# A change to a kernel

A Trainium2 kernel in raw Bass. Each change is traced through the code before it is run; then its result is given, and at the end why.

## The inputs

From the reference program:

~~~python
D_MODEL = 1024
BATCH = 1
SEQ = 2048
DEPTH = 1
N_MIXERS = 4
BLOCK = 128
EPS = 1e-6
SB_HEADS = 16
SB_HEAD_DIM = D_MODEL // SB_HEADS
SB_WIDTH = SB_HEADS * SB_HEAD_DIM
GM_WIDTH = 2 * D_MODEL
GM_CHUNK = 128
GM_GROUPS = 16
CV_WIDTH = 2 * D_MODEL
CV_KERNEL = 31
FX_HEADS = 16
FX_HEAD_DIM = D_MODEL // FX_HEADS
FX_WIDTH = FX_HEADS * FX_HEAD_DIM
kernel_name = "hybrid_sb_gmlp_conv_fox_trunk"
_drawn_inputs = setup_inputs
def setup_inputs(seed: int = 0) -> dict:
    key = jax.random.key(seed)
    ks = iter(jax.random.split(key, 32))
    nA, nB, nC, nD = _layer_counts()
    f32 = jnp.float32
    def nrm(shape, scale):
        return jax.random.normal(next(ks), shape, f32) * scale
    def gain(n, width):
        return 1.0 + nrm((n, width), 0.02)
    d_in = D_MODEL ** -0.5
    return {
        "x": nrm((BATCH, SEQ, D_MODEL), 1.0),
        "a_norm": gain(nA, D_MODEL),
        "a_w_in": nrm((nA, D_MODEL, 4 * SB_WIDTH), d_in),
        "a_w_out": nrm((nA, SB_WIDTH, D_MODEL), SB_WIDTH ** -0.5),
        "b_norm": gain(nB, D_MODEL),
        "b_w_in": nrm((nB, D_MODEL, 3 * GM_WIDTH), d_in),
        "b_v_ln_g": gain(nB, GM_WIDTH),
        "b_v_ln_b": nrm((nB, GM_WIDTH), 0.02),
        "b_w_s": nrm((nB, GM_GROUPS, GM_CHUNK, GM_CHUNK), GM_CHUNK ** -0.5),
        "b_b_s": 1.0 + nrm((nB, GM_GROUPS, GM_CHUNK), 0.1),
        "b_w_out": nrm((nB, GM_WIDTH, D_MODEL), GM_WIDTH ** -0.5),
        "c_norm": gain(nC, D_MODEL),
        "c_w_in": nrm((nC, D_MODEL, 3 * CV_WIDTH), d_in),
        "c_conv_w": nrm((nC, CV_KERNEL, CV_WIDTH), CV_KERNEL ** -0.5),
        "c_conv_b": nrm((nC, CV_WIDTH), 0.02),
        "c_ln_g": gain(nC, CV_WIDTH),
        "c_ln_b": nrm((nC, CV_WIDTH), 0.02),
        "c_w_out": nrm((nC, CV_WIDTH, D_MODEL), CV_WIDTH ** -0.5),
        "d_norm": gain(nD, D_MODEL),
        "d_w_in": nrm((nD, D_MODEL, 4 * FX_WIDTH + FX_HEADS), d_in),
        "d_b_f": 3.0 + nrm((nD, FX_HEADS), 0.5),
        "d_w_out": nrm((nD, FX_WIDTH, D_MODEL), FX_WIDTH ** -0.5),
        "final_norm": 1.0 + nrm((D_MODEL,), 0.02),
    }
def setup_inputs(seed=0):
    import zlib
    import numpy as np
    out = dict(_drawn_inputs(seed))
    spreads = {}
    factors = {'a_norm': 4.658, 'final_norm': 2.825}
    for name, (base, spread) in spreads.items():
        noise = np.random.default_rng([zlib.crc32(name.encode()), seed]).standard_normal(out[name].shape)
        drawn = base * np.exp(spread * noise) if base else spread * noise
        out[name] = __import__('jax').numpy.asarray(drawn.astype(out[name].dtype))
    for name, factor in factors.items():
        out[name] = (out[name] * factor).astype(out[name].dtype)
    return out
~~~

## The kernel

This version passes the check below. Parts that the changes do not touch are left out, as marked.

~~~python
import concourse.bass as bass
from concourse import mybir
from contextlib import ExitStack
F32 = mybir.dt.float32
F32R = mybir.dt.float32r
BF16 = mybir.dt.bfloat16
ALU = mybir.AluOpType
ACT = mybir.ActivationFunctionType
P = 128
S = 2048
D = 1024
H = 16
DH = D // H
KT = D // P
NB = S // P
CH = 512
NC = S // CH
CB = CH // P
EPS = 1e-6
Z_SCALE = DH ** -0.5
HD = D // 2
HH = H // 2
GB = 2
GT = GB * P
SCRATCH = 1024
KB = 1024
AT_IDENT = SCRATCH + 128
AT_HT_HI = AT_IDENT + 512
AT_HT_LO = AT_HT_HI + 64 * KB
BASE = AT_HT_LO + 64 * KB
AT_W = [(BASE + 8 * KB * b, BASE + 8 * KB * b + 4 * KB) for b in range(2)]
AT_Y = BASE + 16 * KB
AT_Q = [BASE + 86 * KB, BASE + 92 * KB]
AT_U = BASE + 32 * KB
AT_RT = BASE + 56 * KB
AT_DV = BASE + 72 * KB
AT_PAIR = BASE + 80 * KB
AT_OST = BASE + 82 * KB
AT_A = BASE + 84 * KB
AT_B = BASE + 85 * KB
AT_MASK = BASE + 88 * KB
AT_VT = BASE + 90 * KB
AT_SMALL = AT_VT + 512
AT_WV = [(BASE, BASE + 16 * KB), (BASE + 32 * KB, BASE + 48 * KB)]
AT_XT = [BASE + 64 * KB, BASE + 68 * KB, BASE + 72 * KB]
AT_XROW = [BASE + 76 * KB, BASE + 84 * KB]
AT_VST = BASE + 80 * KB
AT_JUNK = BASE + 92 * KB
AT_VFIRST = AT_U + 16 * KB
AT_WSTAGE = [(BASE + a * KB, BASE + b * KB) for a, b in ((16, 24), (20, 28), (84, 76))]
RW = len(AT_WSTAGE)
AT_WO_HI = AT_HT_HI
AT_WO_LO = AT_HT_LO
AT_SLOT = [(AT_HT_HI + 32 * KB, AT_HT_HI + 40 * KB, AT_HT_LO + 32 * KB),
           (AT_HT_HI + 48 * KB, AT_HT_HI + 56 * KB, AT_HT_LO + 48 * KB)]
AT_SLOT += [(BASE + at * KB, BASE + (at + 8) * KB, BASE + (at + 16) * KB) for at in (0, 24, 48)]
AT_XAGAIN = [AT_HT_LO + 40 * KB, AT_HT_LO + 44 * KB, BASE + 72 * KB, BASE + 76 * KB]
AT_NORM_ROW = AT_HT_LO + 56 * KB
AT_JUNK2 = AT_HT_LO + 60 * KB
AT_STAT2 = AT_HT_LO + 62 * KB
def place(nc, name, shape, dt, offset):
    return nc.alloc_sbuf_tensor_at(name, shape, dt, offset=offset)
def as_f32(ap):
    return ap.bitcast(F32)
QPM = 3 * KT
LAST_G = KT - 2
def column_tiles():
    tiles = []
    for i in range(KT):
        tiles += [("k", i), ("q", i)]
        if i >= 2:
            tiles.append(("g", i - 2))
    return tiles + [("g", i) for i in range(LAST_G, KT)]
# ... lines 74 to 82 left out
    first, last = number["g", LAST_G], number["g", KT - 1]
    order += [(first, 2), (first, 0), (last, 2), (last, 0), (first, 1), (last, 1), (first, 3), (last, 3)]
    return [(t, 2 * c + f) for t, c in order for f in range(2)]
TILES = column_tiles()
GROUPS = projection_groups()
NT = len(TILES)
NG = len(GROUPS)
GROUP_OF = {(TILES[t][0], TILES[t][1], c // 2): g for g, (t, c) in enumerate(GROUPS)}
FIRST_G = [min(g for g, (t, _) in enumerate(GROUPS) if t == n) for n in range(NT)]
FINAL_G = [max(g for g, (t, _) in enumerate(GROUPS) if t == n) for n in range(NT)]
def high_stores(g):
    return sum(16 for t, _ in GROUPS[:g + 1] if TILES[t][0] != "g")
def low_stores(g):
    return 16 * (g + 1)
GATES_STORED = low_stores(NG - 1)
def column_tile_index(tile):
    kind, pair = tile
    return {"q": 0, "k": KT, "g": 2 * KT}[kind] + pair
STEPS = [(h, c, j, r) for h in range(H) for c in range(NC) for j in range(c, NC) for r in range(CB)]
HS = len(STEPS) // H
NS = len(STEPS)
PAIR = 2
NU = NS // CB
LEAD = 2
RU, RO = 3, 1
HALF = P // 2
GW = CH // 2
LEAD_SCORES = LEAD * CB
TURN_AFTER = 4
WARM = 9
BEFORE = 10
def groups_of_slots():
    slots, g, s = {}, BEFORE, -LEAD
    while g < NG:
        two = s < 0 or s % (HS // CB) == 0 or s % (4 * HS // CB) == 2 * HS // CB + 4
        slots[s] = list(range(g, min(g + (2 if two else 1), NG)))
        g, s = g + len(slots[s]), s + 1
    return slots
SLOT_GROUPS = groups_of_slots()
DONE = [-LEAD_SCORES - 1] * BEFORE + [CB * n + CB - 1 for n in sorted(SLOT_GROUPS) for _ in SLOT_GROUPS[n]]
LOAD_W = {DONE[FINAL_G[t - 2]] + 1: t for t in range(2, NT)}
HI_W = {n + 5: t for n, t in LOAD_W.items()}
PARTS = 4
WO_FROM = [DONE[GROUP_OF["g", KT - 1, c]] + 1 for c in range(2)]
WO_AT = {WO_FROM[k // (KT // 2)] + k % (KT // 2): k for k in range(KT)}
WO_HIGH_AT = {n + 6: k for n, k in WO_AT.items()}
def each_head(offsets):
    return {max(HS * h + at, -LEAD_SCORES): (h, j) for h in range(H) for j, at in enumerate(offsets) if h or j > 1}
PAIR_LOAD = each_head((-36, -24, -14, -2))
PAIR_DIF = each_head((-32, -20, -12, 0))
PAIR_HI = each_head((-28, -18, -6, 2))
PAIR_LO = each_head((-26, -16, -4, 4))
TG = S // GT
OUTM = GB * 2 * QPM
RG = len(AT_SLOT)
RX = len(AT_XAGAIN)
SHORT_FROM = DONE[GROUP_OF["g", KT - 1, 2]] + 1
LAST_K_FROM = NS - HS + 4 * CB + 3
REST_FROM = DONE[NG - 1] + 1
PIECE = 2
PIECES = KT // PIECE
PIECE_STEP = [SHORT_FROM + 8, SHORT_FROM + 11, SHORT_FROM + 14, LAST_K_FROM + 4] + [REST_FROM + at for at in (6, 7, 8, 10)]
LAST_PIECE_STEP = PIECE_STEP[-1] + 8
SUM_AT = {n: i for i, n in enumerate(PIECE_STEP)}
GATE_AT = {n + 4: i for i, n in enumerate(PIECE_STEP)}
HIGH_AT = {n + 8: i for i, n in enumerate(PIECE_STEP)}
OUT_SLOT = NU - 2
LAST_SLOT = LAST_PIECE_STEP // CB
def score_cols(m):
    _, c, j, r = STEPS[m]
    return r * P if j == c else 0
def sigma_block(m):
    _, c, j, r = STEPS[m]
    return CB - 1 - r if j == c else r
def turn_width(m):
    _, c, j, _ = STEPS[m]
    return (sigma_block(m) + 1) * P if j == c else CH
def chunk_end(u):
    h, c, j, _ = STEPS[CB * u]
    return NC * h + c if j == NC - 1 else None
def blocks_before(m):
    return turn_width(m - 1) // P if m % PAIR else 0
def blocks_of_pair(p):
    return (turn_width(PAIR * p) + turn_width(PAIR * p + 1)) // P
def inside(u):
    return 0 <= u < NU
CHAIN = 5
def rms_chain(nc, dve, chain, count, mean_sq, root, recip, tmp):
    def link(ins):
        nonlocal count
        ins.then_inc(chain, 1)
        count = count + 1
        dve.wait_ge(chain, count)
# ... lines 176 to 181 left out
def all_stages(nc, x, xT, a_norm, w_v, w_qkg, w_out, wo_low_parts, v_dram, qk_hi, qk_lo, g_dram, o_hi, o_lo,
                         final_norm, out):
    with ExitStack() as ctx:
        def sem(name):
            return ctx.enter_context(nc.semaphore(name))
        def sems(name, count):
            return [sem(f"{name}{n}") for n in range(count)]
# ... lines 189 to 216 left out
        u_t = [[place(nc, f"u{n}_{r}", [P, CH], F32, AT_U + 2 * KB * (CB * n + r)) for r in range(CB)] for n in range(RU)]
# ... lines 218 to 238 left out
        def pb(name):
            return ctx.enter_context(nc.psum_tensor(name, [P, CH], F32))
        z_ps = [pb(f"z_ps{n}") for n in range(3)]
        turn_ps = [ctx.enter_context(nc.psum_tensor(f"turn_ps{n}", [P, 2, CH], F32)) for n in range(2)]
        t_ps = [turn_ps[n // 2][:, n % 2, :] for n in range(4)]
        o_ps = pb("o_ps")
        p_ps = z_ps[1:]
# ... lines 246 to 287 left out
        s_plo = sem("made_lo_ready")
        s_k = sems("k_chunk_loaded", NC)
        s_q = sems("q_chunk_loaded", 2)
        s_const = sem("constants_ready")
        s_z = sem("scores_ready")
        s_u = sem("u_ready")
# ... lines 294 to 336 left out
        LAST = NB - 1
        LAST_PARTS = [slice(0, CH), slice(CH, CH + CH // 2), slice(CH + CH // 2, D)]
        def block_of(s):
            return s // CB, slice((s % CB) * P, (s % CB + 1) * P)
        def piece_ks(i):
            k = i % PIECES * PIECE
            return slice(k, k + PIECE)
        def y_banks(n):
            return y_ps[max(n - 1, 0) % len(y_ps)]
        last_banks = y_banks(LAST) + [y_banks(LAST - 3)[0]]
        def half(f):
            return slice(f * KT // 2, (f + 1) * KT // 2)
        def quarter(q):
            return slice(2 * q, 2 * q + 2)
        def loads_of_xT(n):
            return n // 3 + (1 if n % 3 == 2 else 0)
        def v_stored(eng, v):
            eng.wait_ge(s_vout[v % 2], sum(32 if n % NB else 16 for n in range(v % 2, v + 1, 2)))
        def turned(p):
            return turn_ps[p % 2][:, :, 0:blocks_of_pair(p) * HALF].rearrange("p half (t n) -> p half t n", n=HALF)
        def by_halves(tile, p):
            return tile[:, 0:blocks_of_pair(p) * P].rearrange("p (t half n) -> p half t n", half=2, n=HALF)
        def bank_of(g):
            if g < BEFORE:
                return p_ps[g % 2]
            return p_ps[SLOT_GROUPS[DONE[g] // CB].index(g)]
        def dv_free(eng, h, j):
            if h and j < NC - 1:
                eng.wait_ge(s_dvused, (NC - 1) * (h - 1) + j + 1)
            if h and j == NC - 1:
                eng.wait_ge(s_o, NC * h)
        with nc.Block() as block:
            @block.sync
            def _(sp):
                def load_x(s):
                    if s >= 2:
                        sp.wait_ge(s_sumsq, s - 1)
                    sp.dma_start(xrow[s % 2][:], x[s * P:(s + 1) * P, :]).then_inc(s_x[s % 2], 16)
                def load_xT(n):
                    if n >= 3:
                        sp.wait_ge(s_hlo, n - 2)
                    sp.dma_start(xt[n % 3][:], xT[n % NB]).then_inc(s_xT[n % 3], 16)
                def load_first(b, q):
                    sp.dma_start(xt[b][:, quarter(q), :], xT[b][:, quarter(q), :]).then_inc(s_xTq[b][q], 16)
                def load_wv_first(k):
                    sp.dma_start(wv_raw[0][:, k, :], w_v[0, :, k, :]).then_inc(s_wvraw[0][k], 16)
                def load_wv_second(q):
                    sp.dma_start(wv_raw[1][:, quarter(q), :], w_v[1, :, quarter(q), :]).then_inc(s_wvraw[1][q], 16)
                def load_pair(h, j):
                    d = NC * h + j
                    if d:
                        sp.wait_ge(s_dlo, d)
                    blocks = slice(j * CB, (j + 1) * CB)
                    sp.dma_start(va[:], v_dram[h, 0:P, blocks, :]).then_inc(s_va, 16)
                    sp.dma_start(vb[:], v_dram[h, 1:P + 1, blocks, :]).then_inc(s_va, 16)
                def load_w(t):
                    if t >= 2:
                        sp.wait_ge(s_p, FINAL_G[t - 2] + 1)
                    sp.dma_start(w_raw[t % 2][:], w_qkg[column_tile_index(TILES[t])]).then_inc(s_wraw[t % 2], 16)
                def load_out_weight(k):
                    if k == 0:
                        sp.wait_ge(s_sumsq, NB)
                    if k >= RW:
                        sp.wait_ge(s_wost[k % RW], 16 * (k // RW))
                    sp.dma_start(stage_raw[k % RW][:], w_out[k * P:(k + 1) * P, :]).then_inc(s_woraw[k % RW], 16)
                def store_out_weight(k):
                    rows = slice(k * P, (k + 1) * P)
                    sp.wait_ge(s_wolo, k + 1)
                    sp.dma_start(wo_low_parts[rows, :], as_f32(stage_lo[k % RW][:])).then_inc(s_wost[k % RW], 16)
                def out_weights_stored(k):
                    for n in range(RW):
                        sp.wait_ge(s_wost[n], 16 * len(range(n, k + 1, RW)))
                def load_k(h, j):
                    sp.wait_ge(s_ghi, high_stores(GROUP_OF["k", h // 2, j]))
                    sp.wait_ge(s_gst, low_stores(GROUP_OF["k", h // 2, j]))
                    if h:
                        sp.wait_ge(s_z, STEPS.index((h - 1, j, j, CB - 1)) + 1)
                    rows, cols = slice(D + h * DH, D + (h + 1) * DH), slice(j * CH, (j + 1) * CH)
                    for tile, src in ((k_hi, qk_hi), (k_lo, qk_lo)):
                        sp.dma_start(as_f32(tile[0:HALF, cols]), src[rows, cols]).then_inc(s_k[j], 16)
                        sp.dma_start(as_f32(tile[HALF:P, cols]), src[rows, cols]).then_inc(s_k[j], 16)
                def load_q(h, c):
                    sp.wait_ge(s_ghi, high_stores(GROUP_OF["q", h // 2, c]))
                    sp.wait_ge(s_gst, low_stores(GROUP_OF["q", h // 2, c]))
                    before = (h, c - 2) if c >= 2 else (h - 1, c + 2)
                    if before[0] >= 0:
                        sp.wait_ge(s_z, STEPS.index((*before, NC - 1, CB - 1)) + 1)
                    rows, cols = slice(h * DH, (h + 1) * DH), slice(c * CH, (c + 1) * CH)
                    for tile, src in ((q_hi, qk_hi), (q_lo, qk_lo)):
                        blocks = src[rows, cols].rearrange("p (i two t) -> p two i t", two=PAIR, t=P)
                        for odd in range(PAIR):
                            here = as_f32(tile[c % 2][odd * HALF:(odd + 1) * HALF, :]).rearrange("p (i t) -> p i t", t=P)
                            sp.dma_start(here, blocks[:, odd]).then_inc(s_q[c % 2], 16)
                def chunk_stored(c):
                    sp.wait_ge(s_oout[c % RO], 32 * ((NC * (H - 1) + c) // RO + 1))
                def load_group(t, k, loaded):
                    rows, cols = slice(k.start * P, k.stop * P), slice(t * GT, (t + 1) * GT)
                    for tile, src in ((oa, o_hi), (ob, o_lo), (gt, g_dram)):
                        sp.dma_start(tile[t % RG][:, k, :], src[rows, cols].rearrange("(k p) t -> p k t", p=P)).then_inc(loaded, 16)
                def load_xy(b):
                    if b >= RX:
                        sp.wait_ge(s_stored[b % RX], 16 * (b // RX))
                    sp.dma_start(xy[b % RX][:], x[b * P:(b + 1) * P, :]).then_inc(s_xy[b % RX], 16)
                load_wv_first(0)
                sp.dma_start(norm_col[:], a_norm).then_inc(s_norm, 16)
                load_first(0, 0)
                load_wv_first(1)
                load_first(1, 0)
                for q in range(1, KT // 2):
                    load_wv_first(2 * q)
                    load_first(0, q)
# ... lines 448 to 487 left out
                for n in range(-LEAD_SCORES, NS):
# ... lines 489 to 513 left out
                    if n in WO_AT:
# ... lines 515 to 517 left out
                        rows = slice(k * P, (k + 1) * P)
                        sp.dma_start(wo_raw[:, k, :], w_out[rows, :]).then_inc(s_woagain[k], 16)
                        sp.dma_start(as_f32(wo_lo[:, k, :]), wo_low_parts[rows, :]).then_inc(s_wolow, 16)
                    if n == SHORT_FROM:
                        sp.wait_ge(s_p, GROUP_OF["g", KT - 1, 2] + 1)
# ... lines 523 to 536 left out
                    if n == NS - 2:
                        sp.wait_ge(s_z, NS)
                        sp.wait_ge(s_gst, GATES_STORED)
                        chunk_stored(1)
                        load_group(2, slice(0, KT), s_in[2])
                    if n == NS - 1:
                        sp.wait_ge(s_t, NS // PAIR)
                        load_group(3, slice(0, KT), s_in[3])
                sp.wait_ge(s_o, H * NC)
# ... lines 546 to 563 left out
            def _(pool):
# ... lines 565 to 572 left out
                def weight_normed(t, ks):
                    if ks.start == 0:
                        pool.wait_ge(s_wraw[t % 2], 16 * (t // 2 + 1))
                    for k in ks:
                        last = nc.gpsimd.tensor_scalar(w_raw[t % 2][:, k, :], w_raw[t % 2][:, k, :], norm_col[:, k:k + 1], None, ALU.mult)
                    if ks.stop == KT:
                        last.then_inc(s_wnormed, 1)
                def weight_lo(t, ks):
                    if ks.start == 0:
                        pool.wait_ge(s_whi, t + 1)
                    for k in ks:
                        last = nc.gpsimd.tensor_tensor(w_lo[t % 2][:, k, :], w_raw[t % 2][:, k, :],
                                                       as_f32(w_hi[t % 2][:, k, :]), ALU.subtract)
                    if ks.stop == KT:
                        last.then_inc(s_wlo, 1)
                def dif(h, j):
                    d = NC * h + j
                    pool.wait_ge(s_va, 32 * (d + 1))
                    nc.gpsimd.tensor_tensor(va[:], vb[:], va[:], ALU.subtract).then_inc(s_dif, 1)
                def dv_low(h, j):
                    d = NC * h + j
                    pool.wait_ge(s_dhi, d + 1)
                    blocks = slice(j * CB, (j + 1) * CB)
                    nc.gpsimd.tensor_tensor(dv_head[:, blocks, DH:P], va[:], as_f32(dv_head[:, blocks, 0:DH]),
                                            ALU.subtract).then_inc(s_dlo, 1)
# ... lines 598 to 617 left out
            def _(pe):
                def turn_scale(s):
                    c, tok = block_of(s)
                    pe.wait_ge(s_chain, CHAIN * (s + 1))
                    nc.tensor.transpose(row_ps[c][:, tok], scale[:, s:s + 1].to_broadcast([P, P]), ident[:]).then_inc(s_row, 1)
                def products(v, ks):
                    f, (c, tok) = v // NB, block_of(v % NB)
                    for k in ks:
                        for n, (a, b) in enumerate(((hT_hi, wv_hi[f]), (hT_hi, wv_lo[f]), (hT_lo, wv_hi[f]))):
                            last = nc.tensor.matmul(v_ps[v % len(v_ps)][:], a[:, c, k, tok], b[:, k, :],
                                                    start=(k == 0 and n == 0), stop=(k == KT - 1 and n == 2))
                    return last
                pe.wait_ge(s_ident, 2)
                for _ in range(WARM):
                    nc.tensor.matmul(z_ps[0][:, 0:P], ident[:], ident[:], start=True, stop=True)
                for q in range(KT // 2):
                    for v in range(2):
                        if q == KT // 2 - 1:
                            pe.wait_ge(s_hlo, v + 1)
                        else:
                            pe.wait_ge(s_qlo, 2 * q + v + 1)
                        for k in range(2 * q, 2 * q + 2):
                            if v == 0:
                                pe.wait_ge(s_wvlo, k + 1)
                            last = products(v, [k])
                        if q == KT // 2 - 1:
                            last.then_inc(s_v, 1)
                for v in range(2, 2 * NB):
                    if v == 2:
# ... lines 647 to 653 left out
                    products(v, range(KT // 2))
                    if TURN_AFTER <= v < NB + TURN_AFTER:
                        turn_scale(v - TURN_AFTER)
                    if v == 2:
                        pe.wait_ge(s_hlo, v + 1)
                    products(v, range(KT // 2, KT)).then_inc(s_v, 1)
                def project(g):
                    t, c = GROUPS[g]
                    cols = slice(c % 2 * GW, (c % 2 + 1) * GW)
                    if g == FIRST_G[t]:
                        pe.wait_ge(s_wlo, t + 1)
                    if t < 2:
                        pe.wait_ge(s_hlo, NB + (c // 2 + 1) * CB)
                    for n in range(QPM):
                        k, (a, b) = n // 3, ((w_hi, hT_hi), (w_hi, hT_lo), (w_lo, hT_hi))[n % 3]
                        last = nc.tensor.matmul(bank_of(g)[:, 0:GW], a[t % 2][:, k, :], b[:, c // 2, k, cols],
                                                start=(n == 0), stop=(n == QPM - 1))
                    last.then_inc(s_p, 1)
                def scores(m, banks):
                    _, c, j, r = STEPS[m]
                    tau = slice(r // PAIR * P, (r // PAIR + 1) * P)
                    for n, (a, b) in enumerate(((q_hi, k_hi), (q_lo, k_hi), (q_hi, k_lo))):
                        for odd in range(PAIR):
                            rows = slice(odd * HALF, (odd + 1) * HALF)
                            lo = score_cols(m + odd)
                            sig = slice(j * CH + lo, (j + 1) * CH)
                            last = nc.tensor.matmul(banks[odd][:, 0:CH - lo], a[c % 2][rows, tau], b[rows, sig],
                                                    start=(n == 0), stop=(n == 2))
                            if n == 2:
                                last.then_inc(s_z, 1)
                def scores_first(u):
                    h, c, j, _ = STEPS[CB * u]
                    if c == 0:
                        pe.wait_ge(s_k[j], 64 * (h + 1))
                    if j == c:
                        pe.wait_ge(s_q[c % 2], 64 * (2 * h + c // 2 + 1))
                    if u:
                        pe.wait_ge(s_u, CB * u)
                    pe.wait_ge(s_plo, SLOT_GROUPS[u - LEAD - 1][0] + 1 if u else BEFORE)
                    scores(CB * u, z_ps[0:2])
                def scores_second(u):
                    pe.wait_ge(s_u, CB * u + 1)
                    if u:
                        pe.wait_ge(s_plo, SLOT_GROUPS[u - LEAD - 1][-1] + 1)
                    scores(CB * u + PAIR, (z_ps[2], z_ps[0]))
                def turns(p):
                    for m in range(PAIR * p, PAIR * p + PAIR):
                        _, c, j, _ = STEPS[m]
                        r = sigma_block(m)
                        for t in range(turn_width(m) // P):
                            lo = t * P if j == c else 0
                            at = (blocks_before(m) + t) * HALF
                            for half in range(2):
                                rows = slice(half * HALF, (half + 1) * HALF)
                                last = nc.tensor.transpose(turn_ps[p % 2][:, half, at:at + HALF],
                                                           u_t[m // CB % RU][t][rows, r * P - lo:(r + 1) * P - lo], ident[rows, rows])
                    last.then_inc(s_t, 1)
                def weigh(m):
                    h, c, j, r = STEPS[m]
                    w = turn_width(m)
                    if c == 0 and r == 0:
                        pe.wait_ge(s_dlo, NC * h + j + 1)
                    begin, end = j == c and r == 0, j == NC - 1 and r == CB - 1
                    if begin and NC * h + c:
                        pe.wait_ge(s_ost, NC * h + c)
                    p = m // PAIR
                    if m % PAIR == 0:
                        pe.wait_ge(s_lo, p + 1)
                    here = slice(blocks_before(m) * P, blocks_before(m) * P + w)
                    weights = dv_head[:, j * CB + sigma_block(m), :]
                    nc.tensor.matmul(o_ps[:, 0:w], weights, rt_hi[p % 2][:, here], start=begin, stop=False)
                    last = nc.tensor.matmul(o_ps[:, 0:w], weights, rt_lo[p % 2][:, here], start=False, stop=end)
                    if end:
                        last.then_inc(s_o, 1)
                    elif j == c and r == CB - 1:
                        last.then_inc(s_dvused, 1)
                def put_out(start, stop):
                    for i in range(start, stop):
                        t, half, m = i // OUTM, i // QPM, i % QPM
                        n, f, k = half // 2, half % 2, m // 3
                        if i == 0:
                            pe.wait_ge(s_woparts, KT)
                            pe.wait_ge(s_wolow, 16 * KT)
                            pe.wait_ge(s_plo, NG)
                            pe.wait_ge(s_u, NS)
                        if half == 0 and m % (3 * PIECE) == 0:
                            pe.wait_ge(s_plow, k // PIECE + 1)
                        if i == OUTM:
                            pe.wait_ge(s_plow, 2 * PIECES)
                        if t >= 2 and i % OUTM == 0:
                            pe.wait_ge(s_mlo, t - 1)
                        if m == 0 and n == 1:
                            pe.wait_ge(s_res, f + 1)
                        if m == 0 and n == len(y_ps):
                            pe.wait_ge(s_ost, H * NC)
                        if m == 0 and n >= len(y_ps) + 1:
                            pe.wait_ge(s_res, 2 * (n - len(y_ps)) + f + 1)
                        a, b = ((m_hi, wo_hi), (m_hi, wo_lo), (m_lo, wo_hi))[m % 3]
                        tok = slice(n % GB * P, (n % GB + 1) * P)
                        last = nc.tensor.matmul(y_banks(n)[f][:], a[t % RG][:, k, tok], b[:, k, f * CH:(f + 1) * CH],
                                                start=(m == 0), stop=(m == QPM - 1))
                        if m == QPM - 1:
                            last.then_inc(s_y, 1)
                for g in range(BEFORE):
                    if g < 2:
                        pe.wait_ge(s_vst, 2 * NB)
                    else:
                        pe.wait_ge(s_plo, g - 1)
                    project(g)
                pe.wait_ge(s_vfirst, 16)
                for k in range(KT):
                    last = nc.tensor.transpose(t_ps[3][:, k * NB:(k + 1) * NB], v_first[:, k * P:(k + 1) * P], ident[0:NB, 0:NB])
                last.then_inc(s_vturned, 1)
                for s in range(-LEAD, NU):
                    if inside(s + LEAD):
                        scores_first(s + LEAD)
                    if s == 0:
                        pe.wait_ge(s_vT, 1)
                    if inside(s):
                        pe.wait_ge(s_r, CB * s + CB)
                        turns(2 * s)
                        turns(2 * s + 1)
                    if inside(s + LEAD):
                        scores_second(s + LEAD)
                    for n, g in enumerate(SLOT_GROUPS.get(s, [])):
                        if inside(s + LEAD):
                            pe.wait_ge(s_u, CB * (s + LEAD) + 2 + n)
                        project(g)
                    if s >= OUT_SLOT:
                        put_out((s - OUT_SLOT) * QPM, (s - OUT_SLOT + 1) * QPM)
                    if inside(s):
                        for m in range(CB * s, CB * s + CB):
                            weigh(m)
                put_out((NU - OUT_SLOT) * QPM, TG * OUTM - QPM)
                pe.wait_ge(s_res, 2 * (LAST - 3) + 2)
                for cols, bank in zip(LAST_PARTS[1:], last_banks[1:]):
                    for k in range(KT):
                        for n, (a, b) in enumerate(((m_hi, wo_hi), (m_hi, wo_lo), (m_lo, wo_hi))):
                            last = nc.tensor.matmul(bank[:, 0:cols.stop - cols.start],
                                                    a[(TG - 1) % RG][:, k, (GB - 1) * P:GB * P], b[:, k, cols],
                                                    start=(k == 0 and n == 0), stop=(k == KT - 1 and n == 2))
                    last.then_inc(s_y, 1)
            @block.scalar
            def _(act):
                def square(s):
                    act.wait_ge(s_x[s % 2], 16 * (s // 2 + 1))
                    if s:
                        act.wait_ge(s_sumsq, s)
                    nc.scalar.activation(junk[:], xrow[s % 2][:], ACT.Square, accum_out=stat[:, s, 0:1]).then_inc(s_sumsq, 1)
                def root(s):
                    act.wait_ge(s_mean, s + 1)
                    nc.scalar.activation(stat[:, s, 2:3], stat[:, s, 1:2], ACT.Sqrt).then_inc(s_root, 1)
                def h_hi(n):
                    c, tok = block_of(n % NB)
                    if n < NB:
                        act.wait_ge(s_xT[n % 3], 16 * loads_of_xT(n))
                    else:
                        act.wait_ge(s_scaled, n - NB + 1)
                        act.wait_ge(s_v, n + 1)
                    nc.scalar.activation(hT_hi[:, c, :, tok], xt[n % 3][:], ACT.Copy).then_inc(s_hhi, 1)
                def first_hi(b, q):
                    c, tok = block_of(b)
                    act.wait_ge(s_xTq[b][q], 16)
                    nc.scalar.activation(hT_hi[:, c, quarter(q), tok], xt[b][:, quarter(q), :],
                                         ACT.Copy).then_inc(s_hhi if q == KT // 2 - 1 else s_qhi, 1)
                def third_hi(f):
                    c, tok = block_of(2)
                    act.wait_ge(s_xThalf if f == 0 else s_xT[2], 16)
                    nc.scalar.activation(hT_hi[:, c, half(f), tok], xt[2][:, half(f), :],
                                         ACT.Copy).then_inc(s_halfhi if f == 0 else s_hhi, 1)
                def wv_high(f, k):
                    act.wait_ge(s_wvraw[f][k if f == 0 else k // 2], 16)
                    nc.scalar.activation(wv_hi[f][:, k, :], wv_raw[f][:, k, :], ACT.Copy, scale=norm_col[:, k:k + 1]).then_inc(s_wvhi, 1)
                def empty_v(v):
# ... lines 828 to 834 left out
                    heads = slice(f * HH, (f + 1) * HH)
                    rows = vst[v % 2][:].rearrange("p (h n) -> p h n", h=HH)
                    act.dma_start(v_dram[heads, 0:P, t, :].rearrange("h p n -> p h n"), rows).then_inc(s_vout[v % 2], 16)
                    if t:
                        act.dma_start(v_dram[heads, P:P + 1, t - 1, :].rearrange("h p n -> p h n"), rows[0:1]).then_inc(s_vout[v % 2], 16)
                def dv_hi(h, j):
                    d = NC * h + j
                    act.wait_ge(s_dif, d + 1)
                    dv_free(act, h, j)
                    nc.scalar.activation(dv_head[:, j * CB:(j + 1) * CB, 0:DH], va[:], ACT.Copy).then_inc(s_dhi, 1)
                def weight_hi(t):
                    act.wait_ge(s_wnormed, t + 1)
                    nc.scalar.activation(w_hi[t % 2][:], w_raw[t % 2][:], ACT.Copy).then_inc(s_whi, 1)
                def made_high(g):
                    kind = TILES[GROUPS[g][0]][0]
                    act.wait_ge(s_p, g + 1)
                    if g:
                        act.wait_ge(s_plo, g)
                        act.wait_ge(s_ghi, high_stores(g - 1))
                    if kind == "g":
                        nc.scalar.activation(as_f32(made_hi[:]), bank_of(g)[:, 0:GW], ACT.Sigmoid).then_inc(s_phi, 1)
                    else:
                        nc.scalar.activation(made_hi[:], bank_of(g)[:, 0:GW], ACT.Copy).then_inc(s_phi, 1)
                def made_place(g):
                    t, c = GROUPS[g]
                    kind, pair = TILES[t]
                    row = pair * P + (D if kind == "k" else 0)
                    return kind, slice(row, row + P), slice(c * GW, (c + 1) * GW)
                def store_high(g):
                    kind, rows, cols = made_place(g)
                    if kind != "g":
                        act.wait_ge(s_phi, g + 1)
                        act.dma_start(qk_hi[rows, cols], as_f32(made_hi[:])).then_inc(s_ghi, 16)
                def store_low(g):
                    kind, rows, cols = made_place(g)
                    act.wait_ge(s_plo, g + 1)
                    act.dma_start((g_dram if kind == "g" else qk_lo)[rows, cols], as_f32(made_lo[:])).then_inc(s_gst, 16)
                def out_weight_hi(k):
                    act.wait_ge(s_woraw[k % RW], 16 * (k // RW + 1))
                    nc.scalar.activation(stage_hi[k % RW][:], stage_raw[k % RW][:], ACT.Copy).then_inc(s_wohi, 1)
                def out_weight_high(k):
                    act.wait_ge(s_woagain[k], 16)
                    nc.scalar.activation(wo_hi[:, k, :], wo_raw[:, k, :], ACT.Copy).then_inc(s_woparts, 1)
                def stick(m):
                    w = CH - score_cols(m)
                    r = m % CB
                    act.wait_ge(s_z, m + 1)
                    nc.scalar.activation(u_t[(m // CB) % RU][r][:, 0:w], z_ps[r % 3][:, 0:w],
                                         ACT.Sigmoid, scale=-Z_SCALE).then_inc(s_u, 1)
                def hi(p):
                    act.wait_ge(s_t, p + 1)
                    nc.scalar.activation(by_halves(rt_hi[p % 2][:], p), turned(p), ACT.Copy).then_inc(s_hi, 1)
                def empty(e):
                    act.wait_ge(s_o, e + 1)
                    if e >= RO:
                        act.wait_ge(s_oout[e % RO], 32 * (e // RO))
                    nc.scalar.activation(o_st[e % RO][:], o_ps[:], ACT.Copy).then_inc(s_ost, 1)
                def store_o(e):
                    h, c = e // NC, e % NC
                    rows, cols = slice(h * DH, (h + 1) * DH), slice(c * CH, (c + 1) * CH)
                    act.wait_ge(s_ost, e + 1)
                    act.dma_start(o_hi[rows, cols], o_st[e % RO][0:DH, :]).then_inc(s_oout[e % RO], 16)
                    act.dma_start(o_lo[rows, cols], o_st[e % RO][DH:P, :]).then_inc(s_oout[e % RO], 16)
                def piece_start(i):
                    t, k = i // PIECES, piece_ks(i)
                    act.wait_ge(s_psum, i + 1)
                    for j in range(k.start, k.stop):
                        for b in range(GB):
                            part = oa[t][:, j, b * P:(b + 1) * P]
                            first = t * GB + b
                            last = nc.scalar.activation(part, part, ACT.Identity, bias=vT[:, j, first:first + 1])
                    last.then_inc(s_pstart, 1)
                def piece_high(i):
                    t, k = i // PIECES, piece_ks(i)
                    act.wait_ge(s_pgated, i + 1)
                    nc.scalar.activation(m_hi[t][:, k, :], oa[t][:, k, :], ACT.Copy).then_inc(s_phigh, 1)
                def gated_high(t):
                    act.wait_ge(s_gated, t - 1)
                    nc.scalar.activation(m_hi[t % RG][:], oa[t % RG][:], ACT.Copy).then_inc(s_mhi, 1)
                def y_root(n):
                    act.wait_ge(s_ymean, n + 1)
                    nc.scalar.activation(stat2[:, n % RX, 2:3], stat2[:, n % RX, 1:2], ACT.Sqrt).then_inc(s_yroot, 1)
                def finish(n):
                    act.wait_ge(s_res, 2 * n + 2)
                    if n:
                        act.wait_ge(s_ysq, n)
                    nc.scalar.activation(junk2[:], xy[n % RX][:], ACT.Square, accum_out=stat2[:, n % RX, 0:1]).then_inc(s_ysq, 1)
                    y_root(n)
                    act.wait_ge(s_out, n + 1)
                    act.dma_start(out[n * P:(n + 1) * P, :], xy[n % RX][:]).then_inc(s_stored[n % RX], 16)
                def finish_last():
                    for f, cols in enumerate(LAST_PARTS):
                        act.wait_ge(s_res, 2 * LAST + f + 1)
                        act.wait_ge(s_ysq, LAST + f)
                        nc.scalar.activation(junk2[:, cols], xy[LAST % RX][:, cols], ACT.Square, scale=D ** -0.5,
                                             accum_out=last_sums[:, f:f + 1]).then_inc(s_ysq, 1)
                    y_root(LAST)
                    act.wait_ge(s_out, LAST + 1)
                    act.dma_start(out[LAST * P:(LAST + 1) * P, 0:CH], xy[(LAST + 1) % RX][:, 0:CH]).then_inc(s_stored[LAST % RX], 16)
# ... lines 934 to 1014 left out
            def _(dve):
                def mean(s):
                    dve.wait_ge(s_sumsq, s + 1)
                    nc.vector.tensor_scalar(stat[:, s, 1:2], stat[:, s, 0:1], 1.0 / D, EPS, ALU.mult, ALU.add).then_inc(s_mean, 1)
                def chain(s):
                    dve.wait_ge(s_root, s + 1)
                    rms_chain(nc, dve, s_chain, CHAIN * s, stat[:, s, 1:2], stat[:, s, 2:3], scale[:, s:s + 1], stat[:, s, 3:4])
                def scaled(s):
                    n = NB + s
                    c, tok = block_of(s)
                    dve.wait_ge(s_xT[n % 3], 16 * loads_of_xT(n))
                    dve.wait_ge(s_row, s + 1)
                    row = row_ps[c][:, tok].unsqueeze(1).to_broadcast([P, KT, P])
                    nc.vector.tensor_tensor(xt[n % 3][:], xt[n % 3][:], row, ALU.mult).then_inc(s_scaled, 1)
                def h_lo(n):
                    c, tok = block_of(n % NB)
                    dve.wait_ge(s_hhi, n + 1)
                    nc.vector.tensor_tensor(hT_lo[:, c, :, tok], xt[n % 3][:], as_f32(hT_hi[:, c, :, tok]),
                                            ALU.subtract).then_inc(s_hlo, 1)
                def first_lo(b, q):
                    c, tok = block_of(b)
                    last = q == KT // 2 - 1
                    dve.wait_ge(s_hhi if last else s_qhi, b + 1 if last else 2 * q + b + 1)
                    nc.vector.tensor_tensor(hT_lo[:, c, quarter(q), tok], xt[b][:, quarter(q), :],
                                            as_f32(hT_hi[:, c, quarter(q), tok]), ALU.subtract).then_inc(s_hlo if last else s_qlo, 1)
                def third_lo(f):
                    c, tok = block_of(2)
                    dve.wait_ge(s_halfhi if f == 0 else s_hhi, 1 if f == 0 else 3)
                    nc.vector.tensor_tensor(hT_lo[:, c, half(f), tok], xt[2][:, half(f), :], as_f32(hT_hi[:, c, half(f), tok]),
                                            ALU.subtract).then_inc(s_halflo if f == 0 else s_hlo, 1)
                def wv_low(f, k):
                    dve.wait_ge(s_wvhi, KT * f + k + 1)
                    nc.vector.scalar_tensor_tensor(wv_lo[f][:, k, :], wv_raw[f][:, k, :], norm_col[:, k:k + 1],
                                                   as_f32(wv_hi[f][:, k, :]), ALU.mult, ALU.subtract).then_inc(s_wvlo, 1)
                def out_weight_lo(k):
                    dve.wait_ge(s_wohi, k + 1)
                    nc.vector.tensor_tensor(stage_lo[k % RW][:], stage_raw[k % RW][:], as_f32(stage_hi[k % RW][:]),
                                            ALU.subtract).then_inc(s_wolo, 1)
                def made_low(g):
                    kind = TILES[GROUPS[g][0]][0]
                    dve.wait_ge(s_phi, g + 1)
                    if g:
                        dve.wait_ge(s_gst, low_stores(g - 1))
                    if kind == "g":
                        nc.vector.tensor_tensor(as_f32(made_lo[:]), bank_of(g)[:, 0:GW], as_f32(made_hi[:]), ALU.mult).then_inc(s_plo, 1)
                    else:
                        nc.vector.tensor_tensor(made_lo[:], bank_of(g)[:, 0:GW], as_f32(made_hi[:]), ALU.subtract).then_inc(s_plo, 1)
                def scan(m):
                    _, c, j, r = STEPS[m]
                    u = u_t[(m // CB) % RU][r][:, 0:CH - score_cols(m)]
                    start, other, op = 1.0, unbroken[:, 0:CH - score_cols(m)], ALU.max
                    if j != c:
# ... lines 1067 to 1069 left out
                        dve.wait_ge(s_r, m - CB + 1)
                    dve.wait_ge(s_u, m + 1)
                    nc.vector.tensor_tensor_scan(u, u, other, start, ALU.mult, op).then_inc(s_r, 1)
                def lo(p):
                    dve.wait_ge(s_hi, p + 1)
                    nc.vector.tensor_tensor(by_halves(rt_lo[p % 2][:], p), turned(p),
                                            by_halves(as_f32(rt_hi[p % 2][:]), p), ALU.subtract).then_inc(s_lo, 1)
                def piece_sum(i):
                    t, k = i // PIECES, piece_ks(i)
                    dve.wait_ge(s_in[t], 48)
                    if i == PIECES - 1:
                        dve.wait_ge(s_first, 48)
                    nc.vector.tensor_tensor(oa[t][:, k, :], oa[t][:, k, :], ob[t][:, k, :], ALU.add).then_inc(s_psum, 1)
                def piece_gate(i):
                    t, k = i // PIECES, piece_ks(i)
                    dve.wait_ge(s_pstart, i + 1)
                    nc.vector.tensor_tensor(oa[t][:, k, :], oa[t][:, k, :], gt[t][:, k, :], ALU.mult).then_inc(s_pgated, 1)
                def piece_low(i):
                    t, k = i // PIECES, piece_ks(i)
                    dve.wait_ge(s_phigh, i + 1)
                    nc.vector.tensor_tensor(m_lo[t][:, k, :], oa[t][:, k, :], as_f32(m_hi[t][:, k, :]), ALU.subtract).then_inc(s_plow, 1)
                def group_start(t):
                    dve.wait_ge(s_in[t % RG], 48 * (t // RG + 1))
                    nc.vector.tensor_tensor(oa[t % RG][:], oa[t % RG][:], ob[t % RG][:], ALU.add).then_inc(s_sum, 1)
                    dve.wait_ge(s_sum, t - 1)
                    blocks = oa[t % RG][:].rearrange("p k (b t) -> p k b t", t=P)
                    start_v = vT[:, :, t * GB:(t + 1) * GB].unsqueeze(3).to_broadcast([P, KT, GB, P])
                    nc.vector.tensor_tensor(blocks, blocks, start_v, ALU.add).then_inc(s_start, 1)
                def gated(t):
                    dve.wait_ge(s_start, t - 1)
                    nc.vector.tensor_tensor(oa[t % RG][:], oa[t % RG][:], gt[t % RG][:], ALU.mult).then_inc(s_gated, 1)
                def gated_low(t):
                    dve.wait_ge(s_mhi, t - 1)
                    nc.vector.tensor_tensor(m_lo[t % RG][:], oa[t % RG][:], as_f32(m_hi[t % RG][:]), ALU.subtract).then_inc(s_mlo, 1)
                def residual(n, f):
                    if f == 0:
                        dve.wait_ge(s_xy[n % RX], 16 * (n // RX + 1))
                    dve.wait_ge(s_y, 2 * n + f + 1)
                    cols = slice(f * CH, (f + 1) * CH)
                    nc.vector.tensor_tensor(xy[n % RX][:, cols], y_banks(n)[f][:], xy[n % RX][:, cols], ALU.add).then_inc(s_res, 1)
                def norm_block(n):
                    st = stat2[:, n % RX]
                    dve.wait_ge(s_ysq, n + 1)
                    nc.vector.tensor_scalar(st[:, 1:2], st[:, 0:1], 1.0 / D, EPS, ALU.mult, ALU.add).then_inc(s_ymean, 1)
                    dve.wait_ge(s_yroot, n + 1)
                    rms_chain(nc, dve, s_ychain, CHAIN * n, st[:, 1:2], st[:, 2:3], st[:, 3:4], st[:, 0:1])
                    nc.vector.scalar_tensor_tensor(xy[n % RX][:], xy[n % RX][:], st[:, 3:4], norm_row[:], ALU.mult, ALU.mult).then_inc(s_out, 1)
                def last_block():
# ... lines 1118 to 1121 left out
                    for f, (cols, bank) in enumerate(zip(LAST_PARTS, last_banks)):
                        dve.wait_ge(s_y, 2 * LAST + f + 1)
                        nc.vector.tensor_tensor(here[:, cols], bank[:, 0:cols.stop - cols.start], here[:, cols], ALU.add).then_inc(s_res, 1)
                        dve.wait_ge(s_res, 2 * LAST + f + 1)
                        nc.vector.tensor_tensor(scaled_y[:, cols], here[:, cols], norm_row[:, cols], ALU.mult).then_inc(s_scaledy, 1)
                        if f == 1:
                            dve.wait_ge(s_ysq, LAST + 2)
# ... lines 1129 to 1142 left out
                    for f in range(2):
                        cols = slice(f * CH, (f + 1) * CH)
                        nc.vector.tensor_scalar(scaled_y[:, cols], scaled_y[:, cols], st[:, 3:4], st[:, 0:1], ALU.mult, ALU.mult).then_inc(s_out, 1)
                nc.vector.memset(none[:], 0.0).then_inc(s_zero, 1)
                for q in range(KT // 2):
# ... lines 1148 to 1210 left out
def stick_breaking_layer(nc, x, xT, a_norm, w_v, w_qkg, w_out, final_norm, out):
    def scratch(name, shape, dt):
        return nc.dram_tensor(name, shape, dt, kind="Internal").ap()
    v_dram = scratch("v_rows", [H, P + 1, NB, DH], F32)
    qk_hi = scratch("qk_hi_cols", [2 * D, S], F32)
    qk_lo = scratch("qk_lo_cols", [2 * D, S], F32)
    g_dram = scratch("gate_cols", [D, S], F32)
    o_hi = scratch("o_hi_cols", [D, S], F32)
    o_lo = scratch("o_lo_cols", [D, S], F32)
    wo_low_parts = scratch("w_out_lo_rows", [D, D], F32)
    all_stages(nc, x, xT, a_norm, w_v, w_qkg, w_out, wo_low_parts, v_dram, qk_hi, qk_lo, g_dram, o_hi, o_lo, final_norm, out)
def kernel(**inputs):
# ... lines 1223 to 1239 left out
    args = [nc.dram_tensor(name, a.shape, mybir.dt.from_np(a.dtype), kind="ExternalInput").ap() for name, a in arrays.items()]
    out = nc.dram_tensor("out", (S, D), F32, kind="ExternalOutput").ap()
# ... lines 1242 to 1245 left out
~~~

## The check

Each version is built for the chip and then run in the instruction-level simulator with its race detector on. The run must end, and the outputs must be finite and agree with the reference within bounds. A version can fail by a data race, a semaphore race, a deadlock, NaN or inf, wrong values, a read of memory that it has not written, or a refusal by the build. The simulator fills memory that was never written with NaN and refuses most reads of bytes that still belong to an earlier tile.

## Change 1, to the kernel above

~~~diff
--- before.py
+++ after.py
@@ -356,10 +356,20 @@
             return turn_ps[p % 2][:, :, 0:blocks_of_pair(p) * HALF].rearrange("p half (t n) -> p half t n", n=HALF)
         def by_halves(tile, p):
             return tile[:, 0:blocks_of_pair(p) * P].rearrange("p (t half n) -> p half t n", half=2, n=HALF)
+        def diagonal(u):
+            return STEPS[CB * u][1] == STEPS[CB * u][2]
+        def score_bank(m):
+            bank, lo = m % CB % 3, 0
+            if diagonal(m // CB) and m % CB == CB - 1:
+                bank, lo = 1, CH - P
+            return z_ps[bank][:, lo:lo + CH - score_cols(m)]
         def bank_of(g):
             if g < BEFORE:
                 return p_ps[g % 2]
-            return p_ps[SLOT_GROUPS[DONE[g] // CB].index(g)]
+            s = DONE[g] // CB
+            if g != SLOT_GROUPS[s][0]:
+                return z_ps[2]
+            return z_ps[0 if inside(s + LEAD) and diagonal(s + LEAD) else 1]
         def dv_free(eng, h, j):
             if h and j < NC - 1:
                 eng.wait_ge(s_dvused, (NC - 1) * (h - 1) + j + 1)
@@ -423,10 +433,10 @@
                         sp.wait_ge(s_z, STEPS.index((*before, NC - 1, CB - 1)) + 1)
                     rows, cols = slice(h * DH, (h + 1) * DH), slice(c * CH, (c + 1) * CH)
                     for tile, src in ((q_hi, qk_hi), (q_lo, qk_lo)):
-                        blocks = src[rows, cols].rearrange("p (i two t) -> p two i t", two=PAIR, t=P)
-                        for odd in range(PAIR):
-                            here = as_f32(tile[c % 2][odd * HALF:(odd + 1) * HALF, :]).rearrange("p (i t) -> p i t", t=P)
-                            sp.dma_start(here, blocks[:, odd]).then_inc(s_q[c % 2], 16)
+                        blocks = src[rows, cols].rearrange("p (r t) -> p r t", t=P)
+                        for low, rs in enumerate((slice(0, CB, 3), slice(1, 3))):
+                            here = as_f32(tile[c % 2][low * HALF:(low + 1) * HALF, :]).rearrange("p (i t) -> p i t", t=P)
+                            sp.dma_start(here, blocks[:, rs]).then_inc(s_q[c % 2], 16)
                 def chunk_stored(c):
                     sp.wait_ge(s_oout[c % RO], 32 * ((NC * (H - 1) + c) // RO + 1))
                 def load_group(t, k, loaded):
@@ -669,16 +679,18 @@
                         last = nc.tensor.matmul(bank_of(g)[:, 0:GW], a[t % 2][:, k, :], b[:, c // 2, k, cols],
                                                 start=(n == 0), stop=(n == QPM - 1))
                     last.then_inc(s_p, 1)
-                def scores(m, banks):
+                def scores(m):
                     _, c, j, r = STEPS[m]
                     tau = slice(r // PAIR * P, (r // PAIR + 1) * P)
+                    steps = (m + 1, m) if diagonal(m // CB) and r == 0 else (m, m + 1)
                     for n, (a, b) in enumerate(((q_hi, k_hi), (q_lo, k_hi), (q_hi, k_lo))):
-                        for odd in range(PAIR):
-                            rows = slice(odd * HALF, (odd + 1) * HALF)
-                            lo = score_cols(m + odd)
-                            sig = slice(j * CH + lo, (j + 1) * CH)
-                            last = nc.tensor.matmul(banks[odd][:, 0:CH - lo], a[c % 2][rows, tau], b[rows, sig],
-                                                    start=(n == 0), stop=(n == 2))
+                        for step in steps:
+                            if diagonal(m // CB) and n == 0 and step % CB == CB - 1:
+                                pe.wait_ge(s_z, CB * (m // CB) + 1)
+                            low = step % CB in (1, 2)
+                            rows = slice(low * HALF, (low + 1) * HALF)
+                            sig = slice(j * CH + score_cols(step), (j + 1) * CH)
+                            last = nc.tensor.matmul(score_bank(step), a[c % 2][rows, tau], b[rows, sig], start=(n == 0), stop=(n == 2))
                             if n == 2:
                                 last.then_inc(s_z, 1)
                 def scores_first(u):
@@ -689,13 +701,13 @@
                         pe.wait_ge(s_q[c % 2], 64 * (2 * h + c // 2 + 1))
                     if u:
                         pe.wait_ge(s_u, CB * u)
-                    pe.wait_ge(s_plo, SLOT_GROUPS[u - LEAD - 1][0] + 1 if u else BEFORE)
-                    scores(CB * u, z_ps[0:2])
+                    pe.wait_ge(s_plo, SLOT_GROUPS[u - LEAD - 1][0] + 1 if u else BEFORE - 1)
+                    scores(CB * u)
                 def scores_second(u):
-                    pe.wait_ge(s_u, CB * u + 1)
-                    if u:
-                        pe.wait_ge(s_plo, SLOT_GROUPS[u - LEAD - 1][-1] + 1)
-                    scores(CB * u + PAIR, (z_ps[2], z_ps[0]))
+                    if not diagonal(u):
+                        pe.wait_ge(s_u, CB * u + 1)
+                    pe.wait_ge(s_plo, SLOT_GROUPS[u - LEAD - 1][-1] + 1 if u else BEFORE)
+                    scores(CB * u + PAIR)
                 def turns(p):
                     for m in range(PAIR * p, PAIR * p + PAIR):
                         _, c, j, _ = STEPS[m]
@@ -767,17 +779,19 @@
                 for s in range(-LEAD, NU):
                     if inside(s + LEAD):
                         scores_first(s + LEAD)
+                        if diagonal(s + LEAD):
+                            scores_second(s + LEAD)
                     if s == 0:
                         pe.wait_ge(s_vT, 1)
                     if inside(s):
                         pe.wait_ge(s_r, CB * s + CB)
                         turns(2 * s)
                         turns(2 * s + 1)
-                    if inside(s + LEAD):
+                    if inside(s + LEAD) and not diagonal(s + LEAD):
                         scores_second(s + LEAD)
                     for n, g in enumerate(SLOT_GROUPS.get(s, [])):
                         if inside(s + LEAD):
-                            pe.wait_ge(s_u, CB * (s + LEAD) + 2 + n)
+                            pe.wait_ge(s_u, CB * (s + LEAD) + (3 if n else 1 if diagonal(s + LEAD) else 2))
                         project(g)
                     if s >= OUT_SLOT:
                         put_out((s - OUT_SLOT) * QPM, (s - OUT_SLOT + 1) * QPM)
@@ -878,8 +892,8 @@
                 def stick(m):
                     w = CH - score_cols(m)
                     r = m % CB
-                    act.wait_ge(s_z, m + 1)
-                    nc.scalar.activation(u_t[(m // CB) % RU][r][:, 0:w], z_ps[r % 3][:, 0:w],
+                    act.wait_ge(s_z, m + 2 if diagonal(m // CB) and r == 0 else m + 1)
+                    nc.scalar.activation(u_t[(m // CB) % RU][r][:, 0:w], score_bank(m),
                                          ACT.Sigmoid, scale=-Z_SCALE).then_inc(s_u, 1)
                 def hi(p):
                     act.wait_ge(s_t, p + 1)
~~~

### Trace

1. The hunks in order.
 - Helpers: `diagonal(u)` is new. `score_bank(m)` sends the r=3 step of a diagonal unit to `z_ps[1]` columns 384:512. `bank_of(g)` now picks `z_ps[0]` or `z_ps[1]` for a slot's first group and `z_ps[2]` for the second.
 - `load_q`: the lower rows of a q tile hold token blocks 0 and 3, the upper rows blocks 1 and 2. `s_q` is touched.
 - `scores`: diagonal r=0/1 are issued as (m+1, m). A wait on `s_z` is added before the r=3 start. Row halves are chosen by `low`.
 - `scores_first`: for u=0 it waits `s_plo` at 9 instead of 10. `scores_second`: the `s_u` wait is dropped for diagonal units.
 - Main PE loop: diagonal `scores_second` moves before `turns`, and the `s_u` waits before `project` change.
 - `stick`: diagonal r=0 waits `s_z >= m+2` and reads `score_bank(m)`.

2. Shapes from `score_bank`. In a diagonal unit, r=0 uses z0[0:512], r=1 uses z1[0:384], r=2 uses z2[0:256], and r=3 uses z1[384:512]. The width 128 equals `CH - score_cols` for r=3. Elsewhere r=0,1,2,3 use z0,z1,z2,z0 at full width. Columns 384:512 of a 512-column bank stay in bounds. No bytes overlap between r=1 and r=3, but both lie in one 2 KiB bank over all 128 partitions.

3. Is the q layout consistent? `slice(0, CB, 3)` gives blocks 0 and 3 and `slice(1, 3)` gives 1 and 2, each [64, 2, 128]. For m=4u, tau is 0: step r=0 has low=0 and reads block 0, r=1 has low=1 and reads block 1. For m=4u+2, tau is columns 128:256: r=2 (low=1) reads block 2, r=3 (low=0) reads block 3. The k tiles carry the same 64 rows in both halves. There are still four DMAs of 16, so 64 per load matches the wait. The values are right.

4. Semaphore counts for unit 0, diagonal. The n=2 pass ends r=1 first (`s_z`=1), then r=0 (`s_z`=2). The second call ends r=2 (3), then r=3 (4). `stick(0)` waits 2, `stick(1)` waits 2, `stick(2)` waits 3, `stick(3)` waits 4. Each needs its own group ended and has it. A middle trip, unit 4 (c=1, j=1): 17 after r=1, 18 after r=0; stick(16) waits 18. The last unit, 159, is diagonal (c=3): 637, 638, 639, 640. `sp.wait_ge(s_z, NS)` with NS=640 is met. Matmuls complete in program order by the Trainium skill's TensorE page, so the swapped pair gives no ambiguous count.

5. Does the r=3 start destroy r=1? The start clears written-bits over all of z1, not data. r=1 runs on rows 64:128 and r=3 on rows 0:64, so these are different row tiles writing one bank. `pe.wait_ge(s_z, CB * (m // CB) + 1)` holds r=3's first matmul until r=1's last has completed. The written values survive and the two TensorE writers are ordered.

6. Who reads z1 meanwhile? `stick(4u+1)` reads z1[0:384] on ScalarE after `s_z >= 4u+2`. That value arrives with the end of r=0, the last matmul of `scores_first`. PE then enters `scores_second(u)`, where `if not diagonal(u): pe.wait_ge(s_u, CB * u + 1)` is skipped and only `s_plo` of an earlier slot is waited on. PE issues, in turn, r=2 to z2 and r=3 to z1[384:512], three times each. Is there any edge from `stick(4u+1)`, which raises `s_u` to 4u+2, to those three r=3 matmuls?

7. Candidates for that edge. `s_u >= CB*u` in `scores_first` covers only the previous unit. `s_z >= 4u+1` is PE's own count. `s_plo` for u=4 is the last group of slot 1, projected before unit 4's scores, so it does not depend on stick(17). The reverse direction: `stick(4u+1)` waits 4u+2, whereas r=3's end is 4u+4. So neither direction is ordered. For u=0 the values are `s_u` nothing, `s_plo` 9 then 10, `s_z` 1: stick(1) is again free beside r=3.

8. What such a pair means. The Trainium skill's PSUM page says that a TensorE write and a ScalarE read of one bank and quadrant at once collide even on disjoint columns, and that the guard must go by bank × quadrant, not by address. Here the output covers partitions 0:128, so all four quadrants are shared. ACT first runs `stick(4u)`, about 186 + 427 ns by the skill's ACTIVATE timing, while PE streams 3 × (256+128) columns. Finishing earlier on PE is a matter of time, not of a semaphore. In unit 0 an `s_plo` wait of 10 can delay PE.

9. Did the replaced code have this pair? The former r=3 wrote z0 behind `s_u >= 4u+1`, the end of the only reader of z0. The replacement loses that wait and puts another open reader's bank under the write. The pair is new.

10. Projection banks. In a slot whose s+LEAD is diagonal, the first group goes to z0 behind `s_u >= 4u+1`; z0's only reader there is stick(4u). Otherwise z1 behind 4u+2, after r=1's stick. The second group uses z2 behind 4u+3, after r=2's stick. The next unit's `scores_first` writes z0 and z1 behind the first group's `s_plo`, and z2 is written in `scores_second` behind the last group's. At the start, g=8 is in z1 and g=9 in z2: waits 9 and 10 match those banks.

11. Deadlock by the moved call? Diagonal `scores_second(u)` now precedes `turns(2s)` and waits for slot s-1's last group. At u=27 slot 24 holds two groups (24 % 40 == 24). If ACT issued that group's `made_high` after `hi(2s)`, a cycle would form. The ACT and DVE step loops are left out, so this is not decidable and carries little weight. The printed waits of PE do not form a cycle: the sticks 4u and 4u+1 can run with `s_z` at 4u+2.

12. Reuse of k and q. `load_k` waits for the diagonal r=3 count of the earlier head, `load_q` for the (NC-1, CB-1) step. Both are the fourth count of their unit, and all reads by PE have completed then. u_t slots are written by stick(m) in the unchanged order.

13. Weighing. Values, counts and shapes hold. The fault found is at the first diagonal unit and at every one after: ACT's read of z1[0:384] by `stick(4u+1)` beside PE's write of z1[384:512], with no edge either way. The forecast is a PSUM bank conflict reported as a race. The remaining doubt is whether the detector compares banks or only bytes; by bytes alone the version would likely pass. The unseen ACT loop order is a lesser risk.

Verdict before the run: it fails with a data race (chance of passing: 37 in 100).

### Result

The version failed with a data race.

~~~text
PsumBankConflict: PSUM bank conflict (core 0): Activation READ(z_ps1) and the earlier PE WRITE(z_ps1) both use PSUM bank 1, partitions 0-31, and nothing orders them: the earlier instruction is PE instruction #1053 and engine Activation is only synchronized with PE instructions through #1047.
Prior Instruction I-3392 :  PE Matmult out=[dt.float32@z_ps1_set+384:[[512, 128], [1, 128]]] in=[dt.float32r@k_lo_twice_83_set+384:[[2048, 64], [1, 128]], dt.float32r@q_hi0_84_set+128:[[256, 64], [1, 128]]] start_tensor_calc=False stop_tensor_calc=True tile_size=(64, 128) tile_position=(0, 0)  update:S[scores_ready]++1
Current Instruction I-18254 : ACT Activation wait:S[scores_ready]>=2 out=[dt.float32@u0_1_90_set:[[512, 128], [1, 384]]] in=[dt.float32@z_ps1_set:[[512, 128], [1, 384]], 0, -0.125, 0] func=ActivationFunctionType.Sigmoid  update:S[u_ready]++1
~~~

## Trying a fix

Step 6 found it. `scores_ready` >= 2 carries Activation through PE #1047, the end of r=0; #1053, six matmuls later, is r=3's last pass into `z_ps1` from column 384. `stick(4u+1)` must count that end, 4u+4; a PE wait there risks the unseen ACT order.

~~~diff
--- before.py
+++ after.py
@@ -893,5 +893,5 @@
                     w = CH - score_cols(m)
                     r = m % CB
-                    act.wait_ge(s_z, m + 2 if diagonal(m // CB) and r == 0 else m + 1)
+                    act.wait_ge(s_z, m + ((2, 3, 1, 1)[r] if diagonal(m // CB) else 1))
                     nc.scalar.activation(u_t[(m // CB) % RU][r][:, 0:w], score_bank(m),
                                          ACT.Sigmoid, scale=-Z_SCALE).then_inc(s_u, 1)
~~~

A diagonal `stick(4u+1)` now waits for 4u+4, past every write of its bank, and the next unit's wait on `s_u` covers reuse. Diagonal `scores_second` needs no stick of its own unit, so the wait closes no printed cycle; unit 27, behind two-group slot 24, depends on the unseen order of `made_high`. Moving `scores_second` ahead of the wait on `s_r` in the main loop may also uncover a race on `u_t`. Chance of passing: 72 in 100.

The patched version passed the check.

The pass confirms the cause, and the patch cures the fault: `stick(4u+1)` reads after r=3's last write, on the simulator and not run on a chip. Since PE completes in order, 4u+4 is no more than that needs. It gives up the read's overlap with the r=2 and r=3 matmuls. The worries over ACT's order and `u_t` guessed at left-out lines; the run met neither.

## Why change 1 failed

The Trainium skill's PSUM page gives the rule: order two engines by bank × quadrant, even on disjoint columns. Before the change, r=3 wrote `z_ps[0]` behind `s_u >= 4u+1`, when that bank's reader had finished.

A chip can be harmed: the skill describes a TensorE write meeting a ScalarE read in one bank and quadrant as `PSUM_COLLISION`, mostly with wrong data read. Whether the two overlap in time here is not run.

The trace in hindsight. The forecast was right. Steps 6 and 7 decided it, and both hold. The result settles step 13's doubt whether the detector "compares banks or only bytes": it reports a bank conflict for disjoint columns. Step 11 left a deadlock at u=27 open because the ACT and DVE loops are left out; it does not occur in the patched version, which keeps the moved `scores_second` and ends.

To carry over. When a change packs a second matmul output into unused columns of a PSUM bank, check that every access by another engine to either output is ordered against all matmuls of the other, in one direction or the other, by bank × quadrant and not by columns.
